# A change to a kernel

A Trainium2 kernel in raw Bass. Each change is traced through the code before it is run; then its result is given, and at the end why.

## The inputs

From the reference program:

~~~python
D_MODEL = 1024
BATCH = 1
SEQ = 1024
DEPTH = 1
DEC_BATCH = 8
DEC_SEQ = 8
PAST_LEN = 4096
PAGE_SIZE = 128
NSA_HEADS = 8
NSA_KV_HEADS = 2
NSA_HD = 64
CMP_BLOCK = 32
CMP_STRIDE = 16
SEL_BLOCK = 64
SEL_TOPN = 8
WINDOW = 512
Q_BLOCK = 128
FORCED_BONUS = 1e4
GDN_HEADS = 4
GDN_HD = 128
GDN_CONV = 4
GDN_CHUNK = 64
MEM_TOKENS = 256
XA_HEADS = 4
XA_HD = D_MODEL // XA_HEADS
D_FF = 2816
FFN_CONV = 3
ROPE_THETA = 10000.0
EPS = 1e-6
NEG = -1e30
NSA_Q_W = NSA_HEADS * NSA_HD
NSA_KV_W = 3 * 2 * NSA_KV_HEADS * NSA_HD
NSA_GATE_W = 3 * NSA_HEADS
GDN_W = GDN_HEADS * GDN_HD
MIX_W = NSA_Q_W + GDN_W
XA_W = XA_HEADS * XA_HD
IN_SPLITS = (NSA_Q_W, NSA_KV_W, NSA_GATE_W, 3 * GDN_W, GDN_W, GDN_HEADS, GDN_HEADS)
IN_COLS = NSA_Q_W + NSA_KV_W + NSA_GATE_W + 4 * GDN_W + 2 * GDN_HEADS
kernel_name = 'hymba_nsa_gdn_convffn_step'
~~~

The reference program's inputs, by name, type and shape:

~~~text
x_prompt: float32 [1, 1024, 1024]
x_sample: float32 [8, 8, 1024]
mem_prompt: float32 [1, 256, 1024]
cache_nsa_kv: float32 [1, 320, 128, 4, 2, 64]
cache_nsa_win: float32 [1, 8, 512, 2, 2, 64]
state_gdn: float32 [1, 8, 4, 128, 128]
cache_gdn_conv: float32 [1, 8, 3, 1536]
cache_ffn_conv: float32 [1, 8, 2, 5632]
cache_mem_kv: float32 [1, 8, 256, 2, 4, 256]
page_table: int32 [8, 32]
attn_norm_w: float32 [1, 1024]
w_in: float32 [1, 1024, 3360]
nsa_q_norm_w: float32 [1, 64]
nsa_k_norm_w: float32 [1, 3, 64]
cmp_pe: float32 [1, 2, 32, 64]
cmp_w: float32 [1, 2, 32, 64, 64]
gdn_conv_w: float32 [1, 4, 1536]
gdn_a_log: float32 [1, 4]
gdn_dt_bias: float32 [1, 4]
gdn_norm_w: float32 [1, 128]
w_out: float32 [1, 1024, 1024]
mem_norm_w: float32 [1, 1024]
w_xk: float32 [1, 1024, 1024]
w_xv: float32 [1, 1024, 1024]
xk_norm_w: float32 [1, 256]
xattn_norm_w: float32 [1, 1024]
w_xq: float32 [1, 1024, 1024]
xq_norm_w: float32 [1, 256]
w_xo: float32 [1, 1024, 1024]
ffn_norm_w: float32 [1, 1024]
w_up: float32 [1, 1024, 5632]
ffn_conv_w: float32 [1, 3, 5632]
ffn_conv_b: float32 [1, 5632]
w_down: float32 [1, 2816, 1024]
~~~

## The kernel

This version passes the check below. Parts that the changes do not touch are left out, as marked.

~~~python
from contextlib import ExitStack
import concourse.bass as bass
from concourse import mybir
F32 = mybir.dt.float32
I32 = mybir.dt.int32
ALU = mybir.AluOpType
ACT = mybir.ActivationFunctionType
AX = mybir.AxisListType.X
ds = bass.ds
P = 128
D = 1024
KD = D // P
SEQ = 1024
NB, NT = 8, 8
SAMP = NB * NT
TOK = SEQ + SAMP
NTILE = 9
# ... lines 18 to 35 left out
WIN = 512
# ... lines 37 to 39 left out
class Stage:
    def __init__(self, nc, name):
        self.nc, self.name, self.ctx, self.sems = nc, name, ExitStack(), []
    def sb(self, name, shape, dt=F32):
        return self.ctx.enter_context(self.nc.sbuf_tensor(f"{self.name}_{name}", shape, dt))
    def ps(self, name, shape=(P, 512), dt=F32):
        return self.ctx.enter_context(self.nc.psum_tensor(f"{self.name}_{name}", list(shape), dt))
    def sem(self, name):
        s = self.nc.alloc_semaphore(f"{self.name}_{name}")
        self.sems.append(s)
        return s
# ... lines 51 to 64 left out
def stage_delta(nc, io, scr, gT, cum, gates, ident, half, keys):
    H, N = 4, 7
    SAMPLE, PAIRS = 8, 4
    LO, HI = slice(0, 64), slice(64, P)
    with Stage(nc, "delta") as st:
# ... lines 70 to 76 left out
        vx = st.sb("vx", [SAMP, 2, NB, P])
        bsel = st.sb("bsel", [SAMP, NB])
# ... lines 79 to 183 left out
        def cols(t):
            return slice(t * P, (t + 1) * P)
# ... lines 186 to 197 left out
        def hd(h):
            return slice(h * P, (h + 1) * P)
# ... lines 200 to 205 left out
        def heads_of(b, r=slice(0, P)):
            return b[r, :].rearrange("p (h n) -> p h n", h=H)
        with nc.Block() as block:
            @block.sync
            def _(sp):
# ... lines 211 to 219 left out
                for b in range(NB):
                    sp.dma_start(io["win_s"][b, 0:WIN - NT, :], io["cache_win"][b, NT:WIN, :]).then_inc(keys.copied, 16)
                    sp.dma_start(io["win_s"][b, WIN - NT:WIN, :], io["wrows"][SEQ + b * NT:SEQ + (b + 1) * NT, :]).then_inc(keys.copied, 16)
# ... lines 223 to 228 left out
                for t in range(2 * PAIRS):
# ... lines 230 to 234 left out
                    if t == 3:
                        sp.wait_ge(state_out, 64)
                        for n in range(4):
                            r, two = slice(2 * n * P, 2 * (n + 1) * P), slice(2 * n, 2 * n + 2)
                            sp.dma_start(keys.rows()[:, two, :], io["rows"][r, 0:384].rearrange("(t p) n -> p t n", p=P)).then_inc(keys.rows_here[n], 16)
                            sp.dma_start(keys.win_keys()[:, two, :], io["wrows"][r, 0:P].rearrange("(t p) n -> p t n", p=P)).then_inc(keys.rows_here[n], 16)
# ... lines 241 to 246 left out
            def _(pe):
# ... lines 248 to 256 left out
                def decay_rows(t):
                    mask = cum[:, 1 if t == SAMPLE else 0, :]
                    per_head(ring("gc", t), lambda h: gates[:, t, 28 + h:29 + h].to_broadcast([P, P]), lambda h: mask).then_inc(ring_done, 1)
# ... lines 260 to 344 left out
                def sample_states(h0):
# ... lines 346 to 349 left out
                    for h in range(h0, h0 + 2):
                        for b in range(NB):
                            t = slice(b * NT, (b + 1) * NT)
# ... lines 353 to 382 left out
                pe.matmul(tiles(w_bank[:, 0:32]), cum[:, 0, :], gates[:, 0:8, 28:32], start=True, stop=True)
                pe.matmul(w_bank[:, 32:36], cum[:, 1, :], gates[:, 8, 28:32], start=True, stop=True)
                pe.matmul(tiles(w_bank[:, 36:68]), whole, gates[:, 0:8, 28:32], start=True, stop=True)
                pe.matmul(w_bank[:, 68:72], cum[:, 2, :], gates[:, 8, 28:32], start=True, stop=True).then_inc(sums_done, 1)
# ... lines 387 to 631 left out
            def _(dve):
# ... lines 633 to 649 left out
                def matrix(t):
                    r = ring_of("kk", t)
                    dve.wait_ge(dec_ready, nth_front(t) + 1)
                    for h in range(H):
                        dve.scalar_tensor_tensor(bm_of(t)[:, h, :], r[:, hd(h)], gates[:, t, 24 + h:25 + h], bm_of(t)[:, h, :], ALU.mult, ALU.mult)
# ... lines 655 to 663 left out
                def values_out(t):
                    r, s = heads_of(ring_of("vt", t)), slot(t)
                    release(dve.tensor_tensor(vb[s][:, :, :], r, col(gates[:, t, 24:28]), ALU.mult))
# ... lines 667 to 709 left out
                def sample_values():
                    dve.wait_ge(back_turned, 1)
                    dve.wait_ge(u_ready[1], 1)
                    dve.tensor_tensor(vn[0:SAMP, :, :], u[1][0:SAMP, :, :], heads_of(w_bank, slice(0, SAMP)), ALU.subtract).then_inc(svn_ready, 1)
                def sample_outputs():
                    dve.wait_ge(sout_done, 1)
                    dve.wait_ge(oin_ready, 1)
                    dve.tensor_tensor(o_in[:, :, :], o_in[:, :, :], heads_of(w_bank, slice(0, SAMP)), ALU.add).then_inc(o_summed, 1)
                def spread(h):
                    dve.tensor_tensor(vx[:, h % 2, :, :], vn[0:SAMP, h, :].unsqueeze(1).to_broadcast([SAMP, NB, P]),
                                      bsel[:, :].unsqueeze(2).to_broadcast([SAMP, NB, P]), ALU.mult).then_inc(vx_ready, 1)
# ... lines 721 to 743 left out
                dve.tensor_tensor(ex[:, 0, :].rearrange("p (t h) -> p t h", h=H), ex[:, 0, :].rearrange("p (t h) -> p t h", h=H), gates[:, :, 24:28], ALU.mult)
# ... lines 745 to 829 left out
def stage_front(nc, io, scr, gT, cum, gates, ident, half):
    SEGS = [(0, 512), (512, 1024), (1024, 1312), (1312, 1824)]
    NORMED = 8
    with Stage(nc, "front") as st:
# ... lines 834 to 842 left out
        conv_buf = st.sb("conv_buf", [P, GCH, NB, 3])
# ... lines 844 to 851 left out
        xs = st.sb("xs", [P, NB, NT + 3])
# ... lines 853 to 871 left out
        cleared = st.sem("cleared")
# ... lines 873 to 900 left out
        with nc.Block() as block:
            @block.sync
            def _(sp):
                rows, wrows = io["rows"], io["wrows"]
# ... lines 905 to 919 left out
                def store(i):
                    row = slice(i * P, (i + 1) * P)
                    sp.wait_ge(nat_kept, 4 * i + 4)
                    sp.wait_ge(rows_ready, i + 1)
                    for out, src in [(scr["qc"][row, :], normed[:, 0:8, :]), (scr["qr"][row, :], rot[:, 0:8, :]),
                                     (rows[row, 0:128], normed[:, 8:10, :]), (rows[row, 256:384], rot[:, 10:12, :]),
                                     (wrows[row, 0:128], rot[:, 12:14, :])]:
                        sp.dma_start(out, src.rearrange("p a b -> p (a b)")).then_inc(stored, 16)
                    for out, src in [(rows[row, 128:256], nat[:, 640:768]), (rows[row, 384:512], nat[:, 896:1024]),
                                     (wrows[row, 128:256], nat[:, 1152:1280]), (scr["z"][row, :], z[:, :]),
                                     (scr["misc"][row, :], gates[:, i, :])]:
# ... lines 931 to 951 left out
            def _(pe):
                pe.wait_ge(cleared, 1)
# ... lines 954 to 1004 left out
            def _(act):
                act.wait_ge(cleared, 1)
# ... lines 1007 to 1031 left out
                def tile(i):
# ... lines 1033 to 1045 left out
                    act.activation(gates[:, i, 0:28], wide[:, 2, 256:284], ACT.Sigmoid, scale=scale)
# ... lines 1047 to 1068 left out
            def _(dve):
# ... lines 1070 to 1076 left out
                dve.sem_inc(cleared, 1)
# ... lines 1078 to 1115 left out
                def heads(i):
# ... lines 1117 to 1145 left out
                    dve.tensor_tensor(gates[:, i, 28:32], y[:, :], a_log[:, :], ALU.mult).then_inc(rows_ready, 1)
# ... lines 1147 to 1160 left out
class Keys:
    def __init__(self, nc, ctx):
# ... lines 1163 to 1165 left out
        self.rows_here = [nc.alloc_semaphore(f"keys_rows_here{n}") for n in range(4)]
        self.copied = nc.alloc_semaphore("keys_copied")
    def states(self):
        return self.room[:, :].rearrange("p (h b n) -> p h b n", h=4, b=NB)
    def rows(self):
# ... lines 1171 to 1173 left out
def stage_channels_and_delta(nc, io, scr, ident, half, ctx):
    with ExitStack() as own:
        gT = own.enter_context(nc.sbuf_tensor("gT", [P, GCH, TOKP], F32))
        cum = own.enter_context(nc.sbuf_tensor("cum", [P, 3, P], F32))
        gates = own.enter_context(nc.sbuf_tensor("gates", [P, NTILE, 32], F32))
        stage_front(nc, io, scr, gT, cum, gates, ident, half)
        keys = Keys(nc, ctx)
        stage_delta(nc, io, scr, gT, cum, gates, ident, half, keys)
    return keys
def stage_prompt_keys(nc, io, scr, ident, half, keys, kbias, vbias, ks, kw, kc, vs, vw, vc, ahead, queries):
    NK, NC = SEQ // P, 66
    wblk = keys.wblk
    with Stage(nc, "pk") as st:
        pe_in = st.sb("pe_in", [P, 2, 32])
        rows, wk, here = keys.rows(), keys.win_keys(), keys.rows_here
# ... lines 1189 to 1208 left out
        with nc.Block() as block:
            @block.sync
            def _(sp):
# ... lines 1212 to 1215 left out
                for k in range(2):
                    queries.load(sp, scr, k)
                    queries.load_flags(sp, io, k)
                    queries.load_gates(sp, scr, k)
                sp.dma_start(queries.wmask[:, :], io["win_mask"]).then_inc(queries.const_here, 16)
                load_mem_weights(sp, io, ahead, 0)
                sp.dma_start(vs[:, :, :], io["rows"][0:SEQ, 384:512].rearrange("(t p) n -> p t n", p=P)).then_inc(v_here, 16)
                sp.dma_start(vw[:, 4:, :], io["wrows"][0:SEQ, 128:256].rearrange("(t p) n -> p t n", p=P)).then_inc(v_here, 16)
# ... lines 1224 to 1231 left out
            def _(pe):
                for t in range(NK):
# ... lines 1234 to 1237 left out
                    for n in range(3):
                        pe.transpose(turned[s][:, n * P:(n + 1) * P], rows[:, t, n * P:(n + 1) * P], ident[:, :])
# ... lines 1240 to 1286 left out
def stage_nsa_prompt_attend(nc, io, scr, ident, half, ks, kw, kc, vs, vw, vc, ahead, queries):
# ... lines 1288 to 1328 left out
    with Stage(nc, "pa") as st:
        qz, gates, bonus, ok, wmask = queries.qz, queries.gates, queries.bonus, queries.ok, queries.wmask
        q_here, ok_here, gates_here, const_here = queries.here, queries.ok_here, queries.gates_here, queries.const_here
# ... lines 1332 to 1364 left out
        cleared = st.sem("cleared")
# ... lines 1366 to 1387 left out
        with nc.Block() as block:
            @block.sync
            def _(sp):
                def load(k):
# ... lines 1392 to 1397 left out
                    queries.load_gates(sp, scr, k)
# ... lines 1399 to 1432 left out
            def _(pe):
# ... lines 1434 to 1448 left out
                def turn_q(k):
                    pe.wait_ge(q_here[k % 2], 64 * (k // 2 + 1))
                    for n in range(2):
                        out = turn(front_turn(k, n))
                        for g in range(4):
                            t = pe.transpose(out[:, g * P:(g + 1) * P], qz[:, k % 2, n, g, :, :].rearrange("p a b -> p (a b)"), ident[:, :])
# ... lines 1455 to 1466 left out
                def cmp_scores(k):
                    out = slot(front_chunk(k))
                    pe.wait_ge(t_ready, front_turn(k, 1) + 1)
                    for g in range(4):
                        for kv in range(2):
                            d = slice(HD * kv, HD * (kv + 1))
                            m = pe.matmul(out[:, kv, g * 64:(g + 1) * 64], qT[d, k % 2, 0, g, :], kc[d, :], start=True, stop=True)
                    m.then_inc(qk_done, 1)
                def scores(v, c):
# ... lines 1476 to 1479 left out
                    for (kind, g2, part, lo, n), at in pieces(k)[c]:
                        for kv in range(2):
                            d = slice(HD * kv, HD * (kv + 1))
# ... lines 1483 to 1498 left out
                def use_cmp(u):
# ... lines 1500 to 1504 left out
                    for kv in range(2):
                        d = slice(HD * kv, HD * (kv + 1))
                        pe.matmul(po[d, 0:256], vc[:, d], pcT[:, k % 3, 4 * kv + 2 * gp:4 * kv + 2 * gp + 2, :].rearrange("p a b -> p (a b)"),
                                  start=True, stop=False, skip_group_check=True)
                def use_block(u, i):
# ... lines 1510 to 1513 left out
                    for kv in range(2):
                        d = slice(HD * kv, HD * (kv + 1))
# ... lines 1516 to 1647 left out
            def _(pool):
# ... lines 1649 to 1687 left out
                pool.wait_ge(cleared, 1)
# ... lines 1689 to 1706 left out
            def _(dve):
# ... lines 1708 to 1724 left out
                def cmp_probs(k):
# ... lines 1726 to 1736 left out
                    dve.wait_ge(gates_here[k % 3], 16 * (k // 3 + 1))
                    if k:
                        dve.wait_ge(t_done, front_turn(k - 1, 3) + 1)
                    dve.tensor_tensor(sg[:, :, :], sc[:, :, :], gates[:, k % 3, 0:24:3].unsqueeze(2).to_broadcast([P, 8, 64]), ALU.mult).then_inc(sg_ready, 1)
# ... lines 1741 to 1780 left out
                def weigh(v):
# ... lines 1782 to 1789 left out
                    for kv in range(2):
                        h = 4 * kv + 2 * gp
                        m = dve.tensor_tensor(sums[:, v % 3, 2 * kv:2 * kv + 2, :], sums[:, v % 3, 2 * kv:2 * kv + 2, :],
                                              gates[:, k % 3, 3 * h:3 * h + 6].rearrange("p (g c) -> p g c", c=3)[:, :, 1:3], ALU.mult)
# ... lines 1794 to 1801 left out
                dve.sem_inc(cleared, 1)
# ... lines 1803 to 1847 left out
class Ahead:
    MAIN = [(0, 0), (0, 1), (0, 2), (1, 0), (1, 1)]
    def __init__(self, nc, ctx):
        self.pages = ctx.enter_context(nc.sbuf_tensor("ahead_pages", [1, NB * NPAGE], I32))
# ... lines 1852 to 1870 left out
class Queries:
    def __init__(self, nc, ctx):
        def sb(name, shape):
            return ctx.enter_context(nc.sbuf_tensor(f"queries_{name}", shape, F32))
        self.qz = sb("qz", [P, 2, 2, 4, 2, HD])
        self.gates = sb("gates", [P, 3, 32])
# ... lines 1877 to 1879 left out
        self.here = [nc.alloc_semaphore(f"queries_here{n}") for n in range(2)]
        self.ok_here = [nc.alloc_semaphore(f"queries_ok_here{n}") for n in range(2)]
        self.gates_here = [nc.alloc_semaphore(f"queries_gates_here{n}") for n in range(3)]
        self.const_here = nc.alloc_semaphore("queries_const_here")
    def load(self, sp, scr, k):
        for n, name in enumerate(("qc", "qr")):
            for kv in range(2):
                src = scr[name][k * P:(k + 1) * P, 256 * kv:256 * (kv + 1)].rearrange("p (g d) -> p g d", d=HD)
                sp.dma_start(self.qz[:, k % 2, n, :, kv, :], src).then_inc(self.here[k % 2], 16)
# ... lines 1889 to 1891 left out
    def load_gates(self, sp, scr, k):
        sp.dma_start(self.gates[:, k % 3, :], scr["misc"][k * P:(k + 1) * P, :]).then_inc(self.gates_here[k % 3], 16)
def stage_nsa_prompt(nc, io, scr, ident, half, kbias, vbias, keys, front, ahead):
    with ExitStack() as ctx:
        def sb(name, shape):
            return ctx.enter_context(nc.sbuf_tensor(name, shape, F32))
# ... lines 1898 to 1903 left out
def stage_nsa(nc, io, scr, ident, half, keys, front, after):
    ahead = Ahead(nc, after)
    with ExitStack() as ctx:
        def sb(name, shape):
            return ctx.enter_context(nc.sbuf_tensor(name, shape, F32))
# ... lines 1909 to 1912 left out
def stage_nsa_sample_attend(nc, io, scr, ident, kbias, vbias, ahead, keys):
    NS, R, BP = 8, 3, NB // 2
    STEPS = BP * NS
    CARRY = 129
    with Stage(nc, "ns") as st:
        last = st.sb("last", [P, 4, 512])
        cT = st.sb("cT", [P, 2, 16, 2, CARRY])
        wab = st.sb("wab", [P, 2, 16, 2, HD])
        kcmp = st.sb("kcmp", [P, 2, 256])
        vT = st.sb("vT", [P, 2, 256])
        vcmp = st.sb("vcmp", [P, 2, 2, P])
        vs2 = st.sb("vs2", [P, 2, 3, NPAGE // 2, P])
        ssel = st.sb("ssel", [P, 3, PAST // 2])
        snew = st.sb("snew", [P, 2, NT])
        win_v = st.sb("win_v", [P, 2, 4, P])
        new_k = st.sb("new_k", [NT, 2, 2, P])
        new_v = st.sb("new_v", [NT, 2, 2, P])
        kwT = st.sb("kwT", [P, 2, WIN])
        knT = st.sb("knT", [P, 2, 2 * NT])
        qz = st.sb("qz", [P, 2, P])
        qT = st.sb("qT", [P, 2, 2, P])
        gates = st.sb("gates", [P, 4, 3])
        gsum = st.sb("gsum", [P, P])
        bonus = st.sb("bonus", [P, 65])
        newb = st.sb("newb", [P, NT])
        winb = st.sb("winb", [P, WIN + NT])
        pc = st.sb("pc", [P, 256])
        swin = st.sb("swin", [P, 2, WIN + NT])
        pp = st.sb("pp", [P, 264])
        imp = st.sb("imp", [P, 65])
        top = st.sb("top", [P, 8])
        rep = st.sb("rep", [P, 65])
        mx = st.sb("mx", [P, 8])
        sums = st.sb("sums", [P, 2, 3])
        parts = st.sb("parts", [P, 5])
        pT = st.sb("pT", [P, 2, 512])
        o = st.sb("o", [P, HD])
        sc = [st.ps(f"sc{k}") for k in range(2)]
        pt = [st.ps(f"pt{k}") for k in range(2)]
        cc = [st.ps(f"cc{k}") for k in range(2)]
        mi = st.ps("mi")
# ... lines 1954 to 1959 stand in the diff
        wv_here = st.sem("wv_here")
        wab_here = st.sem("wab_here")
        here = [[st.sem(f"here{b2}{r}") for r in range(R)] for b2 in range(2)]
        c_kept = [st.sem(f"c_kept{b2}") for b2 in range(2)]
        v_kept = [st.sem(f"v_kept{b2}") for b2 in range(2)]
        sc_done = st.sem("sc_done")
        sc_kept = st.sem("sc_kept")
        kw_done = st.sem("kw_done")
        q_ready = st.sem("q_ready")
        ns_done = st.sem("ns_done")
        nk_kept = st.sem("nk_kept")
        cc_done = st.sem("cc_done")
        kc_kept = st.sem("kc_kept")
        vc_kept = st.sem("vc_kept")
        cs_done = st.sem("cs_done")
        v_turned = st.sem("v_turned")
        v_ready = st.sem("v_ready")
        carg_ready = st.sem("carg_ready")
        cexp_done = st.sem("cexp_done")
        p_ready = st.sem("p_ready")
        imp_done = st.sem("imp_done")
        imp_kept = st.sem("imp_kept")
        warg_ready = st.sem("warg_ready")
        wexp_done = st.sem("wexp_done")
        arg_ready = st.sem("arg_ready")
        exp_done = st.sem("exp_done")
        r_done = st.sem("r_done")
        r_ready = [st.sem(f"r_ready{k}") for k in range(2)]
        pv_done = st.sem("pv_done")
        o_ready = st.sem("o_ready")
        o_out = st.sem("o_out")
        ROUNDS = [("c", 0, 2)] + [("s", 4 * s, 4) for s in range(NS)] + [("n", 0, 2), ("w", 0, 4)]
        NR = len(ROUNDS)
        PLAN = {3: range(0, 4), 4: range(4, 7), 5: range(7, NR)}
        ITEMS = NS + 1
        ROWS = [slice(64 * b2, 64 * b2 + 64) for b2 in range(2)]
        def page_ring(b2, g):
            return last if (b2, g % R) == (1, 2) else ahead.ring(b2, g % R)
        def pages_of(b2, g):
            if (b2, g) in ahead.MAIN:
                return ahead.first_here[b2, g], 64
            return here[b2][g % R], 64 * (g // R + (0 if (b2, g % R) in ahead.MAIN else 1))
        def scored(g):
            return ITEMS * (g // NS) + g % NS + 2
        def third(bp, s):
# ... lines 2005 to 2010 stand in the diff
                def load_q(bp):
                    for b2 in range(2):
                        for kv in range(2):
                            r = slice(64 * b2 + 32 * kv, 64 * b2 + 32 * kv + 32)
# ... lines 2015 to 2025 stand in the diff
                        sp.dma_start(new_v[:, b2, 0, :], io["rows"][tokens(bp, b2), 384:512]).then_inc(wv_here, 16)
                        sp.dma_start(new_v[:, b2, 1, :], io["wrows"][tokens(bp, b2), P:2 * P]).then_inc(wv_here, 16)
                def load_pages(g):
                    if g >= R:
                        sp.wait_ge(c_kept[0], g - R + 1)
                        sp.wait_ge(v_kept[0], g - R + 1)
                        sp.wait_ge(sc_done, scored(g - R))
                    for k in range(4):
                        at = 2 * (g // NS) * NPAGE + 4 * (g % NS) + k
                        page = sp.value_load(ahead.pages[0:1, at:at + 1], min_val=0, max_val=POOL - 1)
                        sp.dma_start(page_ring(0, g)[:, k, :], io["cache_kv"][ds(page, 1), :, :].rearrange("a i n -> (a i) n")).then_inc(here[0][g % R], 16)
                def store_o(bp):
                    sp.wait_ge(o_ready, bp + 1)
                    for b2 in range(2):
# ... lines 2040 to 2048 stand in the diff
                        load_pages(g)
                    if s == 5 and bp < BP - 1:
# ... lines 2051 to 2057 stand in the diff
                            sp.wait_ge(pv_done, NR * bp)
                        load_window_values(bp)
                for b2 in range(2):
                    sp.wait_ge(c_kept[b2], STEPS)
                    sp.wait_ge(v_kept[b2], STEPS)
                sp.wait_ge(sc_done, scored(STEPS - 1))
                for n in range(2):
                    sp.dma_start(ahead.out_weights(n), io["w_out"].rearrange("(k p) n -> p k n", p=P)[:, 4 * n:4 * n + 4, :]).then_inc(ahead.wo_here[n], 16)
                store_o(BP - 1)
                sp.wait_ge(o_out, 64 * BP)
                sp.wait_ge(keys.copied, 256)
            @block.gpsimd
            def _(pool):
                def load_pages(g):
                    if g >= R:
                        pool.wait_ge(c_kept[1], g - R + 1)
                        pool.wait_ge(v_kept[1], g - R + 1)
                        pool.wait_ge(sc_done, scored(g - R))
                    for k in range(4):
                        at = (2 * (g // NS) + 1) * NPAGE + 4 * (g % NS) + k
                        page = pool.value_load(ahead.pages[0:1, at:at + 1], min_val=0, max_val=POOL - 1)
                        pool.dma_start(page_ring(1, g)[:, k, :], io["cache_kv"][ds(page, 1), :, :].rearrange("a i n -> (a i) n")).then_inc(here[1][g % R], 16)
                load_pages(R - 1)
                for g in range(STEPS):
                    if 1 <= g <= STEPS - R:
                        load_pages(g + R - 1)
                    bp, s = g // NS, g % NS
                    for b2 in range(2):
                        pool.wait_ge(*pages_of(b2, g))
                        if bp and s >= 4:
                            pool.wait_ge(pv_done, NR * (bp - 1) + s - 2)
                        elif bp > 1:
                            pool.wait_ge(pv_done, NR * (bp - 2) + s + 6)
# ... lines 2091 to 2103 stand in the diff
                    if bp:
                        act.wait_ge(ns_done, bp)
                    act.activation(knT[:, :, :].rearrange("p a b -> p (a b)"), mi[:, 256:256 + 4 * NT], ACT.Copy).then_inc(q_ready, 1)
                def keep(g):
                    bp, s = g // NS, g % NS
                    for b2 in range(2):
                        act.wait_ge(*pages_of(b2, g))
                        if s % 4 == 0 and g:
                            act.wait_ge(cc_done, 2 * bp + s // 4)
                        if s == 4:
                            act.activation(cT[:, :, :, b2, 0:1].rearrange("p c e n -> p (c e n)"),
                                           cT[:, :, :, b2, CARRY - 1:CARRY].rearrange("p c e n -> p (c e n)"), ACT.Copy)
                        at = 1 + 32 * (s % 4)
                        act.activation(cT[:, :, :, b2, at:at + 32].rearrange("p c e (k n) -> p (c e) k n", k=4),
                                       page_ring(b2, g)[:, :, 0:256].rearrange("p k (a n) -> p a k n", n=8), ACT.Copy).then_inc(c_kept[b2], 1)
                def cmp_exp(bp):
                    act.wait_ge(carg_ready, bp + 1)
                    act.activation(pc[:, 0:255], mi[:, 0:255], ACT.Exp, bias=mx[:, 0:1], accum_out=sums[:, bp % 2, 0:1]).then_inc(cexp_done, 1)
                def win_exp(bp):
                    act.wait_ge(warg_ready, bp + 1)
                    act.activation(swin[:, bp % 2, :], swin[:, bp % 2, :], ACT.Exp, bias=mx[:, 2:3], accum_out=sums[:, bp % 2, 2:3]).then_inc(wexp_done, 1)
                def exps(bp):
                    act.wait_ge(arg_ready, bp + 1)
                    for k in range(4):
                        part = ssel[:, third(bp, 2 * k), 1024 * (k % 2):1024 * (k % 2 + 1)]
                        act.activation(part, part, ACT.Exp, bias=mx[:, 1:2], accum_out=parts[:, k:k + 1]).then_inc(exp_done, 1)
                    part = snew[:, bp % 2, :]
                    act.activation(part, part, ACT.Exp, bias=mx[:, 1:2], accum_out=parts[:, 4:5]).then_inc(exp_done, 1)
                def take(bp, r):
                    act.wait_ge(r_done, bp * NR + r + 1)
                    if r >= 2:
                        act.wait_ge(pv_done, bp * NR + r - 1)
                    if ROUNDS[r][0] == "n":
                        act.activation(pT[0:NT, 1, 0:2 * P], pt[1][0:NT, 0:2 * P], ACT.Copy).then_inc(r_ready[1], 1)
                    else:
                        act.activation(pT[:, 1, :], pt[1][:, :], ACT.Copy).then_inc(r_ready[1], 1)
                def attend(bp, s):
                    for r in PLAN[s]:
                        if r % 2:
                            take(bp, r)
                window(0)
                for bp in range(BP):
                    g = NS * bp
                    for s in range(NS):
                        keep(g + s)
                        if s == 0 and bp:
# ... lines 2150 to 2155 stand in the diff
                            attend(bp - 1, s)
                        if s == 6 and bp < BP - 1:
                            window(bp + 1)
                cmp_exp(BP - 1)
                exps(BP - 1)
                for s in PLAN:
                    attend(BP - 1, s)
            @block.tensor
            def _(pe):
                pe.wait_ge(cleared, 1)
                def window(bp):
                    pe.wait_ge(q_here, 128 * (bp + 1))
                    pe.wait_ge(wk_here, 96 * (bp + 1))
                    if bp > 1:
                        pe.wait_ge(imp_kept, bp - 1)
                    for n in range(2):
                        pe.transpose(mi[:, n * P:(n + 1) * P], qz[:, n, :], ident[:, :])
                    for b2 in range(2):
                        for k in range(2):
                            at = 256 + (2 * b2 + k) * NT
                            t = pe.transpose(mi[:, at:at + NT], new_k[:, b2, k, :], ident[0:NT, 0:NT])
                    t.then_inc(kw_done, 1)
                def window_scores(bp):
                    pe.wait_ge(q_ready, bp + 1)
                    if bp:
                        pe.wait_ge(sc_kept, ITEMS * bp - 1)
                    out = sc[ITEMS * bp % 2]
                    for b2 in range(2):
                        m = pe.matmul(out[ROWS[b2], :], qT[:, bp % 2, 1, ROWS[b2]], kwT[:, b2, :], start=True, stop=True)
                    m.then_inc(sc_done, 1)
                    for b2 in range(2):
                        m = pe.matmul(mi[ROWS[b2], 0:2 * NT], qT[:, bp % 2, 1, ROWS[b2]], knT[:, b2, :], start=True, stop=True)
                    m.then_inc(ns_done, 1)
                def scores(g):
                    bp, s = g // NS, g % NS
# ... lines 2191 to 2234 left out
                def attend(bp, step):
# ... lines 2236 to 2247 left out
                    def use(r):
                        what, at, k = ROUNDS[r]
                        pe.wait_ge(r_ready[r % 2], bp * ((NR + 1 - r % 2) // 2) + r // 2 + 1)
                        for x in range(k):
                            for b2 in range(2):
                                rows = ROWS[b2]
                                p = pT[:, r % 2, x * P + 64 * b2:x * P + 64 * b2 + 64]
                                if what == "c":
                                    mm = pe.matmul(ac[rows, 0:P], p, vcmp[:, b2, x, :], start=(x == 0), stop=(x == 1))
                                elif what == "s":
                                    mm = pe.matmul(ac[rows, P:2 * P], p, vs2[:, b2, third(bp, at // 4), (at + x) % 16, :], start=(r == 1 and x == 0), stop=False, skip_group_check=True)
                                elif what == "w":
                                    mm = pe.matmul(ac[rows, 2 * P:3 * P], p, win_v[:, b2, x, :], start=(x == 0), stop=False, skip_group_check=True)
                                elif x == 0:
                                    mm = pe.matmul(ac[rows, P:2 * P], p[0:NT, :], new_v[:, b2, 0, :], start=False, stop=True, skip_group_check=True)
# ... lines 2263 to 2271 left out
                        for b2 in range(2):
                            pe.wait_ge(v_kept[b2], NS * bp + NS)
                        pe.wait_ge(wv_here, 96 * (bp + 1))
                        if bp:
                            pe.wait_ge(o_ready, bp)
                        turn(0)
                    for r in PLAN[step]:
                        if r + 1 < NR:
                            if r >= 1:
                                pe.wait_ge(r_ready[(r + 1) % 2], bp * ((NR + 1 - (r + 1) % 2) // 2) + (r + 1) // 2)
                            if ROUNDS[r + 1][0] in "sn":
                                pe.wait_ge(exp_done, bp * 5 + r // 2 + 1)
                            turn(r + 1)
                        use(r)
                window(0)
                for bp in range(BP):
                    g = NS * bp
                    window_scores(bp)
                    for s in range(NS):
                        scores(g + s)
                        if s == 0 and bp:
                            cmp_scores(bp - 1)
                            turn_values(bp - 1)
                        if s == 1 and bp:
                            importance(bp - 1)
                        if s == 3:
                            compress(bp, 0)
                        if s in PLAN and bp:
                            attend(bp - 1, s)
                        if s == 6 and bp < BP - 1:
                            window(bp + 1)
                    compress(bp, 1)
                cmp_scores(BP - 1)
                turn_values(BP - 1)
                importance(BP - 1)
                for s in PLAN:
# ... lines 2308 to 2314 stand in the diff
                dve.memset(vcmp[:, :, :, :], 0.0)
                dve.memset(imp[:, :], 0.0)
                dve.memset(cT[:, :, :, :, 0:1].rearrange("p c e b n -> p (c e b n)"), 0.0)
                dve.drain()
                dve.sem_inc(cleared, 1)
                dve.wait_ge(const_here, 64)
                dve.wait_ge(gates_here, 128)
                def keep_scores(g):
                    bp, s = g // NS, g % NS
                    item = ITEMS * bp + s + 1
                    dve.wait_ge(sc_done, item + 1)
                    dve.tensor_copy(ssel[:, third(bp, s), 512 * (s % 4):512 * (s % 4 + 1)], sc[item % 2][:, :]).then_inc(sc_kept, 1)
                def keep_compressed(bp, h):
                    lo = 1 - h
                    at = 127 * h
                    n = 127 + h
                    dve.wait_ge(cc_done, 2 * bp + h + 1)
                    for kv, out in enumerate(cc):
                        d, half = ROWS[kv], ROWS[1 - kv]
                        made = out[:, 0:256].rearrange("p (b n) -> p b n", b=2)[:, :, lo:lo + n]
                        dve.tensor_scalar(kcmp[d, :, at:at + n], made[d], kbias[d, 0:1], None, ALU.add).then_inc(kc_kept, 1)
                        dve.tensor_copy(vT[half, :, at:at + n], made[half]).then_inc(vc_kept, 1)
                def cmp_max(bp):
                    dve.wait_ge(cs_done, bp + 1)
                    dve.tensor_reduce(mx[:, 0:1], mi[:, 0:255], AX, ALU.max)
                    dve.drain()
                    dve.tensor_scalar(mx[:, 0:1], mx[:, 0:1], -1.0, None, ALU.mult).then_inc(carg_ready, 1)
                def keep_values(bp):
                    dve.wait_ge(v_turned, bp + 1)
                    turned = pt[0][:, :].rearrange("p (b x n) -> p b x n", b=2, x=2)
                    for kv in range(2):
                        d, half = ROWS[kv], ROWS[1 - kv]
                        dve.tensor_tensor(vcmp[:, :, 0, d], turned[:, :, 0, half], vbias[:, d].unsqueeze(1).to_broadcast([P, 2, HD]), ALU.add)
                        dve.tensor_tensor(vcmp[0:127, :, 1, d], turned[0:127, :, 1, half], vbias[0:127, d].unsqueeze(1).to_broadcast([127, 2, HD]), ALU.add)
                    dve.drain()
                    dve.sem_inc(v_ready, 1)
                def cmp_probs(bp):
                    dve.wait_ge(cexp_done, bp + 1)
                    s0 = sums[:, bp % 2, 0:1]
                    dve.tensor_scalar(s0, s0, 1e-30, None, ALU.max)
                    dve.drain()
                    dve.reciprocal(s0, s0)
                    dve.drain()
                    dve.tensor_scalar(pc[:, 0:255], pc[:, 0:255], s0, None, ALU.mult).then_inc(p_ready, 1)
                def keep_window(bp):
# ... lines 2360 to 2379 left out
                        dve.tensor_tensor(imp[:, 0:64], imp[:, 0:64], at(k), ALU.add)
                    dve.drain()
                    dve.tensor_tensor(rep[:, :], imp[:, :], bonus[:, :], ALU.add)
                    dve.drain()
                    dve.max(top[:, :], rep[:, :])
                    dve.drain()
                    dve.match_replace(rep[:, :], top[:, :], rep[:, :], 3 * NEG)
                    dve.drain()
                    dve.tensor_scalar(rep[:, :], rep[:, :], 3 * NEG, NEG, ALU.not_equal, ALU.mult)
                    dve.drain()
                def mask(bp, q):
                    s3 = ssel[:, third(bp, 4 * q), :].rearrange("p (s n) -> p s n", n=64)
                    dve.tensor_tensor_reduce(s3, s3, rep[:, 32 * q:32 * q + 32].unsqueeze(2).to_broadcast([P, 32, 64]), 1.0, NEG, ALU.add, ALU.max,
                                             mx[:, 4 + q:5 + q])
                def sel_max(bp):
                    dve.tensor_reduce(mx[:, 6:7], snew[:, bp % 2, :], AX, ALU.max)
                    dve.drain()
                    dve.tensor_reduce(mx[:, 1:2], mx[:, 4:7], AX, ALU.max)
                    dve.drain()
                    dve.tensor_scalar(mx[:, 1:2], mx[:, 1:2], -1.0, None, ALU.mult).then_inc(arg_ready, 1)
                def take(bp, s):
                    for r in PLAN[s]:
                        if r % 2 == 0:
                            dve.wait_ge(r_done, bp * NR + r + 1)
                            if r >= 2:
                                dve.wait_ge(pv_done, bp * NR + r - 1)
                            n = ROUNDS[r][2] * P
                            dve.tensor_copy(pT[:, 0, 0:n], pt[0][:, 0:n]).then_inc(r_ready[0], 1)
                def finish(bp):
                    dve.wait_ge(exp_done, bp * 5 + 5)
                    dve.wait_ge(wexp_done, bp + 1)
                    s2 = sums[:, bp % 2, 1:3]
                    dve.tensor_reduce(sums[:, bp % 2, 1:2], parts[:, :], AX, ALU.add)
                    dve.drain()
                    dve.tensor_scalar(s2, s2, 1e-30, None, ALU.max)
                    dve.drain()
                    dve.reciprocal(s2, s2)
                    dve.drain()
                    dve.tensor_tensor(s2, s2, gates[:, bp, 1:3], ALU.mult)
                    dve.drain()
                    dve.wait_ge(pv_done, bp * NR + NR)
                    if bp:
                        dve.wait_ge(o_out, 64 * bp)
                    for k in range(3):
                        for q in range(4):
                            r = slice(32 * q, 32 * q + 32)
                            src = ac[r, k * P + HD * (q % 2):k * P + HD * (q % 2) + HD]
                            if k == 0:
                                dve.tensor_scalar(o[r, :], src, gates[r, bp, 0:1], None, ALU.mult)
                            else:
                                dve.scalar_tensor_tensor(o[r, :], src, sums[r, bp % 2, k:k + 1], o[r, :], ALU.mult, ALU.add)
                        dve.drain()
                    dve.sem_inc(o_ready, 1)
                for bp in range(BP):
                    g = NS * bp
                    keep_window(bp)
                    for s in range(NS):
                        keep_scores(g + s)
                        if s == 0 and bp:
                            cmp_max(bp - 1)
                            keep_values(bp - 1)
                            cmp_probs(bp - 1)
                        if s == 1 and bp:
                            choose(bp - 1)
                            mask(bp - 1, 0)
                        if s == 2 and bp:
                            mask(bp - 1, 1)
                            sel_max(bp - 1)
                        if s == 3:
                            keep_compressed(bp, 0)
                        if s in PLAN and bp:
                            take(bp - 1, s)
                            if s == 5:
                                finish(bp - 1)
                    keep_compressed(bp, 1)
                cmp_max(BP - 1)
# ... lines 2456 to 2464 left out
def stage_trunk(nc, io, scr, ident, half, ahead):
# ... lines 2466 to 2468 left out
    with Stage(nc, "tr") as st:
# ... lines 2470 to 2492 left out
        w2, t2, kT, v, rows = [early[:, e - n:e] for n, e in zip(sizes, ends)]
# ... lines 2494 to 2501 left out
        buf = w3[:, 7088:7792].rearrange("p (c b k) -> p c b k", b=NB, k=2)
        y = [small[:, n * TOK:(n + 1) * TOK] for n in range(2)]
        xp = [small[:, 2176 + 1026 * n:3202 + 1026 * n] for n in range(2)]
        xs = [small[:, 4228 + 80 * n:4308 + 80 * n].rearrange("p (b t) -> p b t", b=NB) for n in range(2)]
# ... lines 2506 to 2523 left out
        p_s = rows[:, 0:MEM]
        pT_s = rows[:, MEM:2 * MEM].rearrange("p (c n) -> p c n", c=2)
# ... lines 2526 to 2535 left out
        cleared = st.sem("cleared")
# ... lines 2537 to 2602 left out
        with nc.Block() as block:
# ... lines 2604 to 2735 left out
            def _(pe):
# ... lines 2737 to 2769 left out
                def turn_stats(i):
                    pe.wait_ge(st_kept, 3 * i + 3)
                    for t in range(9):
# ... lines 2773 to 2775 left out
                        mm = pe.transpose(m[1][0:n, (t % 4) * P:(t % 4 + 1) * P], rows[:, t * P:t * P + n], ident[:, :])
# ... lines 2777 to 2826 left out
                def sample_values(g):
# ... lines 2828 to 2837 left out
                    for n in range(2):
                        for c in range(2):
                            for b in range(4):
                                r = slice(32 * b, 32 * b + 32)
# ... lines 2842 to 2966 left out
            def _(act):
# ... lines 2968 to 2985 left out
                def keep_stats(i, g):
                    a, b = GROUPS[g][1:]
                    act.wait_ge(st_done, 3 * i + g + 1)
                    act.activation(rows[:, a:b], m[0][:, 0:b - a], ACT.Copy).then_inc(st_kept, 1)
# ... lines 2990 to 3061 left out
            def _(dve):
# ... lines 3063 to 3066 left out
                dve.sem_inc(cleared, 1)
# ... lines 3068 to 3205 left out
                tok = lambda x: x.rearrange("p (b t) -> p b t", t=NT)
                with dve.Fori(0, FT) as fi:
                    for n in range(2):
# ... lines 3209 to 3214 left out
                        dve.tensor_tensor(xs[n][:, :, 2:], tok(acc[n][:, 2, SEQ - 2 * PART:LAST]), tok(rbc[:, SEQ:TOK]), ALU.mult)
# ... lines 3216 to 3219 left out
                        yp, ys = y[n][:, 0:SEQ], tok(y[n][:, SEQ:])
# ... lines 3221 to 3258 left out
        front, after = ExitStack(), ctx.enter_context(ExitStack())
# ... lines 3260 to 3262 left out
OUTS = {
    "yT": (D, TOKP), "rows": (TOKP, 512), "wrows": (TOKP, 256), "gstate_p": (4, P, P), "gstate_s": (NB, 4, P, P),
    "gconvT": (3 * GW, 27), "fconvT": (2 * FF, 18), "mem_kv": (MEM, 2048), "win_s": (NB, WIN, 256),
}
SCRATCH = {
    "qc": (TOKP, 512), "qr": (TOKP, 512), "z": (TOKP, 512), "misc": (TOKP, 32), "mix": (TOKP, 1024), "mixT": (4, P, TOKP),
    "fs": (SAMP, XH), "h1T": (D, TOK), "h2T": (D, TOK),
}
def kernel(**inputs):
# ... lines 3272 to 3284 left out
    a["cache_winT"] = g["cache_nsa_win"].reshape(NB, WIN, 2, P)[:, :, 0].transpose(0, 2, 1)
    a["cache_win"] = g["cache_nsa_win"].reshape(NB, WIN, 256)
    a["state_gdn"] = g["state_gdn"].reshape(NB, 4, P, P)
    a["gconv_bufT"] = g["cache_gdn_conv"].reshape(NB * 3, 3 * GW).T
    a["fconv_bufT"] = g["cache_ffn_conv"].reshape(NB * 2, 2 * FF).T
    cm = g["cache_mem_kv"].reshape(NB, MEM, 2, D)
    a["cache_memT"] = cm[:, :, 0].transpose(0, 2, 1)
    a["cache_memV"] = cm[:, :, 1]
    a["pages"] = g["page_table"].reshape(1, NB * NPAGE)
# ... lines 3294 to 3312 left out
    io = {k: nc.dram_tensor(f"in_{k}", v.shape, mybir.dt.from_np(v.dtype), kind="ExternalInput").ap()
          for k, v in arrays.items()}
    for k, shape in OUTS.items():
        io[k] = nc.dram_tensor(f"out_{k}", shape, F32, kind="ExternalOutput").ap()
    scr = {k: nc.dram_tensor(f"scr_{k}", shape, F32, kind="Internal").ap() for k, shape in SCRATCH.items()}
# ... lines 3318 to 3324 left out
    return (
        c(y[:SEQ]).reshape(1, SEQ, D), c(y[SEQ:TOK]).reshape(NB, NT, D),
        c(o["rows"][:SEQ]).reshape(1, 1, SEQ, 4, 2, HD), c(o["wrows"][SEQ - WIN:SEQ]).reshape(1, 1, WIN, 2, 2, HD),
        c(o["gstate_p"]).reshape(1, 1, 4, P, P), c(gconv[:3]).reshape(1, 1, 3, 3 * GW),
        c(fconv[:2]).reshape(1, 1, 2, 2 * FF), c(o["mem_kv"]).reshape(1, 1, MEM, 2, XH, XD),
        c(o["rows"][SEQ:TOK]).reshape(1, NB, NT, 4, 2, HD), c(o["win_s"]).reshape(1, NB, WIN, 2, 2, HD),
        c(o["gstate_s"]).reshape(1, NB, 4, P, P), c(gconv[3:]).reshape(1, NB, 3, 3 * GW),
        c(fconv[2:]).reshape(1, NB, 2, 2 * FF),
    )
def shape_constants():
# ... lines 3335 to 3337 left out
    pos = np.concatenate([np.arange(SEQ), np.tile(PAST + np.arange(NT), NB), np.zeros(TOKP - TOK)]).astype(f32)
# ... lines 3339 to 3350 left out
    out["bsel"] = (np.arange(SAMP)[:, None] // NT == np.arange(NB)[None, :]).astype(f32)
# ... lines 3352 to 3367 left out
~~~

## The check

Each version is built for the chip and then run in the instruction-level simulator with its race detector on. The run must end, and the outputs must be finite and agree with the reference within bounds. A version can fail by a data race, a semaphore race, a deadlock, NaN or inf, wrong values, a read of memory that it has not written, or a refusal by the build. The simulator fills memory that was never written with NaN and refuses most reads of bytes that still belong to an earlier tile.

## Change 1, to the kernel above

~~~diff
--- before.py
+++ after.py
@@ -1954,6 +1954,7 @@
         ac = st.ps("ac")
         const_here = st.sem("const_here")
         cleared = st.sem("cleared")
+        q_cleared = st.sem("q_cleared")
         q_here = st.sem("q_here")
         gates_here = st.sem("gates_here")
         wk_here = st.sem("wk_here")
@@ -2005,6 +2006,11 @@
             return (2 * bp + s // 4) % 3
         def tokens(bp, b2):
             return slice(SEQ + (2 * bp + b2) * NT, SEQ + (2 * bp + b2 + 1) * NT)
+        def load_window_keys(sp, bp):
+            for b2 in range(2):
+                sp.dma_start(kwT[:, b2, :], io["cache_winT"][2 * bp + b2, :, :]).then_inc(wk_here, 16)
+                sp.dma_start(new_k[:, b2, 0, :], io["wrows"][tokens(bp, b2), 0:P]).then_inc(wk_here, 16)
+                sp.dma_start(new_k[:, b2, 1, :], io["rows"][tokens(bp, b2), 256:384]).then_inc(wk_here, 16)
         with nc.Block() as block:
             @block.sync
             def _(sp):
@@ -2015,11 +2021,6 @@
                             for n, name in enumerate(("qc", "qr")):
                                 src = scr[name][tokens(bp, b2), 256 * kv:256 * (kv + 1)].rearrange("t (g d) -> g t d", g=4)
                                 sp.dma_start(qz[r, n, HD * kv:HD * (kv + 1)], src).then_inc(q_here, 16)
-                def load_window_keys(bp):
-                    for b2 in range(2):
-                        sp.dma_start(kwT[:, b2, :], io["cache_winT"][2 * bp + b2, :, :]).then_inc(wk_here, 16)
-                        sp.dma_start(new_k[:, b2, 0, :], io["wrows"][tokens(bp, b2), 0:P]).then_inc(wk_here, 16)
-                        sp.dma_start(new_k[:, b2, 1, :], io["rows"][tokens(bp, b2), 256:384]).then_inc(wk_here, 16)
                 def load_window_values(bp):
                     for b2 in range(2):
                         sp.dma_start(win_v[:, b2, :, :], io["cache_win"][2 * bp + b2, :, P:2 * P].rearrange("(t p) n -> p t n", p=P)).then_inc(wv_here, 16)
@@ -2040,9 +2041,8 @@
                         for kv in range(2):
                             r = slice(64 * b2 + 32 * kv, 64 * b2 + 32 * kv + 32)
                             sp.dma_start(scr["mix"][tokens(bp, b2), 0:512].rearrange("t (g k d) -> k g t d", g=4, k=2)[kv], o[r, :]).then_inc(o_out, 16)
-                sp.wait_ge(cleared, 1)
+                sp.wait_ge(q_cleared, 1)
                 load_q(0)
-                load_window_keys(0)
                 for g in range(1, STEPS):
                     bp, s = g // NS, g % NS
                     if g >= R:
@@ -2051,7 +2051,7 @@
                         sp.wait_ge(q_ready, bp + 1)
                         load_q(bp + 1)
                         sp.wait_ge(ns_done, bp + 1)
-                        load_window_keys(bp + 1)
+                        load_window_keys(sp, bp + 1)
                     if s == 7:
                         if bp:
                             store_o(bp - 1)
@@ -2091,13 +2091,17 @@
                         pool.tensor_copy(vs2[:, b2, third(bp, s), 4 * (s % 4):4 * (s % 4) + 4, :], page_ring(b2, g)[:, :, 384:512]).then_inc(v_kept[b2], 1)
             @block.scalar
             def _(act):
+                load_window_keys(act, 0)
                 for dst, name in ((newb, "samp_new"), (winb, "samp_win"), (gsum, "gsum"), (bonus, "samp_bonus")):
                     act.dma_start(dst[:, :], io[name]).then_inc(const_here, 16)
+                act.wait_ge(q_here, 128)
+                act.wait_ge(wk_here, 96)
                 act.dma_start(wab[:, :, :, :, :], io["cmp_wab"]).then_inc(wab_here, 16)
-                for b in range(NB):
-                    tok = slice(SEQ + b * NT, SEQ + (b + 1) * NT)
-                    r = slice(64 * (b % 2), 64 * (b % 2) + 64)
-                    act.dma_start(gates[r, b // 2, :], scr["misc"][tok, 0:24].rearrange("t (h c) -> h t c", c=3)).then_inc(gates_here, 16)
+                def load_gates():
+                    for b in range(NB):
+                        tok = slice(SEQ + b * NT, SEQ + (b + 1) * NT)
+                        r = slice(64 * (b % 2), 64 * (b % 2) + 64)
+                        act.dma_start(gates[r, b // 2, :], scr["misc"][tok, 0:24].rearrange("t (h c) -> h t c", c=3)).then_inc(gates_here, 16)
                 def window(bp):
                     act.wait_ge(kw_done, bp + 1)
                     act.activation(qT[:, bp % 2, :, :].rearrange("p a b -> p (a b)"), mi[:, 0:256], ACT.Copy, scale=HD ** -0.5)
@@ -2150,6 +2154,8 @@
                             cmp_exp(bp - 1)
                         if s == 1:
                             win_exp(bp)
+                            if bp == 0:
+                                load_gates()
                         if s == 3 and bp:
                             exps(bp - 1)
                         if s in PLAN and bp:
@@ -2308,7 +2314,7 @@
                     attend(BP - 1, s)
             @block.vector
             def _(dve):
-                dve.memset(qz[:, :, :], 0.0)
+                dve.memset(qz[:, :, :], 0.0).then_inc(q_cleared, 1)
                 dve.memset(pp[:, :], 0.0)
                 dve.memset(pc[:, :], 0.0)
                 dve.memset(kcmp[:, :, :], 0.0)
~~~

### Trace

1. The hunks in order.
 - Semaphores: adds `q_cleared`.
 - Helper: `load_window_keys` moves out of the sync block and takes the engine as an argument. It touches `kwT`, `new_k` and `wk_here`.
 - Sync start: `sp.wait_ge(cleared, 1)` becomes `sp.wait_ge(q_cleared, 1)`, and `load_window_keys(0)` leaves this queue.
 - Sync at s == 5: the call becomes `load_window_keys(sp, bp + 1)`.
 - Scalar start: the first window keys are issued here. Waits on `q_here` 128 and `wk_here` 96 come before the `wab` load. The eight `gates` loads become a function `load_gates`.
 - Scalar loop: `load_gates()` is called at s == 1, bp == 0, after `win_exp(bp)`.
 - Vector start: the `qz` memset increments `q_cleared`.

2. New semaphore and the `qz` clear. `dve.memset(qz[:, :, :], 0.0).then_inc(q_cleared, 1)` is the first Vector instruction, and sync waits for 1 before `load_q(0)`. Does the increment mean the zeros have landed? It is attached to the memset itself; the Trainium skill's PSUM page states that engine-attached updates fire on instruction completion. The DMAs that write parts of `qz` therefore follow the memset. The other buffers cleared before `cleared` (`pp`, `pc`, `kcmp`, `vcmp`, `imp`, `cT`) are not written by sync in its printed lines, so narrowing the wait drops nothing there.

3. Window keys on the scalar queue. `load_window_keys(act, 0)` issues 2 × 3 = 6 DMAs, 96 on `wk_here`. `kwT` and `new_k` are not memset in the printed Vector preamble, so no clear races with these writes. PE reads `new_k` in `window(0)` and `kwT` in `window_scores(0)`, both after `pe.wait_ge(wk_here, 96 * (bp + 1))`, that is 96. `new_k` is [NT, 2, 2, P] and each slice is 8 × 128, which matches the 8 token rows of `tokens`. The name `kwT` exists when the helper is called. This is sound.

4. Can the second load on the same semaphore blur the waits for 96? Sync issues `load_window_keys(sp, 1)` at s == 5 only after `sp.wait_ge(q_ready, 1)` and `sp.wait_ge(ns_done, 1)`. `q_ready` reaches 1 in `window(0)` on ACT, which comes after ACT's `act.wait_ge(wk_here, 96)`. PE had also waited for 96 before raising `kw_done`. Increments beyond 96 follow both waits, so that question closes.

5. The added ACT waits. `load_q(0)` issues 2 (b2) × 2 (kv) × 2 (names) = 8 DMAs, hence 128 on `q_here`. It depends only on `q_cleared`, which Vector raises without waiting for anyone. So `act.wait_ge(q_here, 128)` and `act.wait_ge(wk_here, 96)` are both met. The four constant loads, 64 on `const_here`, are issued before these waits, so Vector's `dve.wait_ge(const_here, 64)` is met as well. The `wab` load is merely later; its consumer is in lines left out, with `wab_here` still raised by the same one DMA.

6. The gates loads. Before, they were issued in ACT's preamble, ahead of any wait on Vector's work. Now they run after `win_exp(0)`. Who needs them first? The Vector preamble keeps
 `dve.wait_ge(const_here, 64)`
 `dve.wait_ge(gates_here, 128)`
 and the diff touches only the first memset of that block. These two waits stand before the function definitions and before the loop whose first call is `keep_window(0)`. Eight loads × 16 = 128, so all eight gates DMAs must land before Vector goes past the line. The only issuer of `gates_here` increments in this stage is `load_gates`.

7. What must ACT pass before `load_gates()`? By hand, ACT does:
 - `window(0)`: waits `kw_done` ≥ 1. PE has `cleared` (raised by Vector before the gates wait), `q_here` 128 and `wk_here` 96, so PE transposes and raises it. ACT passes and raises `q_ready` to 1.
 - s = 0: `keep(0)` waits for pages only (`g` is 0, so no `cc_done` wait). Passes.
 - s = 1: `keep(1)` waits for pages only, since `s % 4` is 1. Passes.
 - `win_exp(0)`: `act.wait_ge(warg_ready, bp + 1)`, that is `warg_ready` ≥ 1, and only then `load_gates()`.

8. Who raises `warg_ready`? The body of `keep_window`, lines 2360 to 2379, is left out, and so is the increment. Could another engine supply it? `win_exp` takes its bias from `mx[:, 2:3]` and works on `swin`, the window scores that leave `sc`. In the printed lines `mx` is written only by Vector. The sync and gpsimd streams show no such increment. ACT's own stream up to `win_exp(0)` contains none. PE reads no SBUF maximum and writes only PSUM, though part of its stream is left out; it could not have produced `mx[:, 2:3]`. The negated maximum must come from `keep_window` on Vector, which Vector runs only after `dve.wait_ge(gates_here, 128)`.

9. The cycle closes. Vector waits at `gates_here` 0 for 128. ACT waits at `warg_ready` 0 for 1 with the gates loads behind that wait on its in-order stream. PE meanwhile does `window_scores(0)`, then some `scores`, and stops for `sc_kept` or PSUM space that Vector never frees. Sync stops on `c_kept`, `v_kept` or `sc_done`. No engine is left to issue the eight gates DMAs. The timing of DMAs does not matter: the order of instructions on ACT and Vector alone fixes it.

10. Remaining places. Are gates otherwise read before their load? The printed uses are in `finish`, after the wait, so a wait moved there would have matched the new load, but the wait still stands in the preamble. The shape and partitions of the gates DMAs are unchanged. No space grows in SBUF or PSUM; one semaphore is added.

11. Weighing. Steps 2 to 5 close the early `q_cleared` and window-key moves. Step 9 is certain on every schedule and is met within the first two steps of pair 0. The forecast is a deadlock between ACT at `win_exp(0)` and Vector at `dve.wait_ge(gates_here, 128)`. The one thing not printed is the `warg_ready` increment itself.

Verdict before the run: it deadlocks (chance of passing: 3 in 100).

### Result

The version deadlocked.

~~~text
DeadlockException: Deadlock detected!
simulate(): machine quiescent with 15 timeline(s) still parked — deadlock:
  Core 0: DVE waits for ACT, ACT waits for DVE.
  The program has branches, so an instruction said to be still to come may never run.
  Core 0: DVE is stuck at I-15112 (EventSemaphore, just before kernel.py:2369): ns_gates_here (Sem130) is 0 and must be >= 128. ACT I-12894 (DMACopy, kernel.py:2104) would add 16, but comes 1 instruction after I-12893, where ACT is stuck; 7 more instructions would add to it.
  Core 0: ACT is stuck at I-12893 (Activation, kernel.py:2128): ns_warg_ready (Sem161) is 0 and must be >= 1. DVE I-15121 (TensorScalarPtr, kernel.py:2377) would add 1, but comes 7 instructions after I-15112, where DVE is stuck; 3 more instructions would add to it.
  Core 0: PE is stuck at I-13173 (Matmult, kernel.py:2203): ns_sc_kept (Sem145) is 0 and must be >= 1. DVE I-15113 (TensorTensor, kernel.py:2369) would add 1, but comes 1 instruction after I-15112, where DVE is stuck; 35 more instructions would add to it.
  Core 0: SP is stuck at I-9177 (TensorLoad, kernel.py:2036): ns_sc_done (Sem144) is 2 and must be >= 3. PE I-13174 (Matmult, kern
~~~

## Trying a fix

Step 9 found it: DVE at I-15112 holds ns_gates_here 0 against 128, ACT at I-12893 ns_warg_ready 0 against 1. The moved load_gates needs its consumer's wait moved too: to finish, where the printed reads of gates stand. That keeps the deferred loads; the message is cut at SP.

~~~diff
--- before.py
+++ after.py
@@ -2325,5 +2325,4 @@
                 dve.sem_inc(cleared, 1)
                 dve.wait_ge(const_here, 64)
-                dve.wait_ge(gates_here, 128)
                 def keep_scores(g):
                     bp, s = g // NS, g % NS
@@ -2413,4 +2412,5 @@
                             dve.tensor_copy(pT[:, 0, 0:n], pt[0][:, 0:n]).then_inc(r_ready[0], 1)
                 def finish(bp):
+                    dve.wait_ge(gates_here, 128)
                     dve.wait_ge(exp_done, bp * 5 + 5)
                     dve.wait_ge(wexp_done, bp + 1)
~~~

Vector can now run keep_window(0) and raise warg_ready, so ACT reaches load_gates at s == 1 of pair 0. The first finish comes in pair 1, and all eight loads, 8 × 16 = 128, precede its reads. The remaining risks are a read of gates in a left-out line, which would now be unguarded, and a race from the early window-key or qz moves that the deadlock hid. Both look unlikely. Chance of passing: 91 in 100.

The patched version passed the check.

The pass confirms that the moved wait breaks the cycle, and in the simulator no early read of `gates` shows, left-out lines included; the patched version was not run on a chip. The patch cures the fault and gives up no part of the change. The wait could stand lower in `finish`, just before `gates[:, bp, 1:3]` is read. The `q_cleared` and window-key hunks were not tested alone, so the pass does not prove each of them.

## Why change 1 failed

The deciding rule comes from the code: a wait must not precede, on its own engine, the increment that the other engine needs in order to issue the awaited DMAs. Before the change ACT issued the gates loads at the head of its stream, ahead of any wait on Vector's work. A chip would hang too, since both engines block in their own streams; the Trainium skill's hang page lists an unsatisfiable set of semaphore waits as a cause of hangs.

The trace in hindsight. The forecast was right, and steps 6 to 9 decided it. Step 8 rested on an inference about left-out lines; the message confirms that DVE makes the increment, behind the gates wait. Step 9 left open whether PE stops for `sc_kept` or PSUM space, and which of three semaphores stops Sync; the message settles these as `sc_kept` and `sc_done`. Step 10's remark that the printed uses of `gates` are in `finish` fits the repair, which puts the wait there. The patched version still has the early `q_cleared` wait and the moved window keys, so the simulator accepts those together; for a chip they rest on steps 2 to 5.

To carry over. When DMA issues are moved later on an engine's stream, list every wait that now stands before them and check that none needs an increment that stands, directly or through other engines, behind a wait for those DMAs.
